# A change to a kernel

A Trainium2 kernel in raw Bass. Each change is traced through the code before it is run; then its result is given, and at the end why.

## The inputs

From the reference program:

~~~python
D_MODEL = 2048
BATCH = 1
SEQ = 256
DEPTH = 1
CTX_LEN = 256
GRID_W = 64
N_DIR = 2
D_MIX = D_MODEL
SSD_WIDTH = D_MIX // 2
GDN_WIDTH = D_MIX - SSD_WIDTH
SSD_HEAD_DIM = 64
SSD_HEADS = SSD_WIDTH // SSD_HEAD_DIM
SSD_GROUPS = 2
SSD_HEADS_PER_GROUP = SSD_HEADS // SSD_GROUPS
SSD_STATE = 128
SSD_CONV_DIM = SSD_WIDTH + 2 * SSD_GROUPS * SSD_STATE
GDN_HEAD_DIM = 128
GDN_HEADS = GDN_WIDTH // GDN_HEAD_DIM
GDN_CONV_DIM = 3 * GDN_WIDTH
CONV_K = 5
CHUNK = 128
EPS = 1e-6
OFF_XBC = D_MIX
OFF_DT = OFF_XBC + SSD_CONV_DIM
OFF_QKV = OFF_DT + N_DIR * SSD_HEADS
OFF_BETA = OFF_QKV + GDN_CONV_DIM
OFF_ALPHA = OFF_BETA + N_DIR * GDN_HEADS
IN_DIM = OFF_ALPHA + N_DIR * GDN_HEADS
DEPTH_2 = 2
ATTN_WIDTH = D_MODEL // 2
CONV_WIDTH = D_MODEL - ATTN_WIDTH
N_HEADS = 8
HEAD_DV = ATTN_WIDTH // N_HEADS
HEAD_DK = HEAD_DV // 2
N_CONV_GROUPS = 8
CONV_K_2 = 3
D_FF = 4 * D_MODEL
NUM_BUCKETS = 32
MAX_DISTANCE = 128
MAX_EXACT = NUM_BUCKETS // 2
Q_BLOCK = 128
NEG = -1e30
def setup_inputs(seed=0):
    out = dict(first_inputs(seed))
    for name, value in second_inputs(seed + 1).items():
        if name != "x":
            out[name + "_2"] = value
    return out
def setup_inputs(seed=0):
    import zlib
    import numpy as np
    out = dict(_drawn_inputs(seed))
    spreads = {}
    factors = {'conv_ssd_b': 4.064,
     'ssd_d': 2.739,
     'gdn_norm_w': 3.864,
     'q_norm_g_2': 7.083,
     'k_norm_g_2': 5.802,
     'lambda_q1_2': 2.673,
     'subln_g_2': 4.763}
    for name, (base, spread) in spreads.items():
        noise = np.random.default_rng([zlib.crc32(name.encode()), seed]).standard_normal(out[name].shape)
        drawn = base * np.exp(spread * noise) if base else spread * noise
        out[name] = jnp.asarray(drawn.astype(out[name].dtype))
    for name, factor in factors.items():
        out[name] = (out[name] * factor).astype(out[name].dtype)
    return out
~~~

## The kernel

This version passes the check below. Parts that the changes do not touch are left out, as marked.

~~~python
import math
import numpy as np
import concourse.bass as bass
from concourse import mybir
from contextlib import ExitStack
F32 = mybir.dt.float32
F32R = mybir.dt.float32r
ACT = mybir.ActivationFunctionType
ALU = mybir.AluOpType
AX = mybir.AxisListType
ds = bass.ds
P = 128
D = 2048
KT = D // P
L = 256
T = 512
# ... lines 17 to 19 left out
TS = 8
# ... lines 21 to 25 left out
HEADS = 8
DK = 64
BUCKETS = 32
LAYERS = 2
LOG_EXP = "natural_log_exp_and_others"
FQ = 4
N_GATE = 16
U_ADA = 0
U_SMALL = 48 - N_GATE
U_GDN = U_SMALL + 1
U_BC = U_GDN + 4 * HG
U_SSD = U_BC + 4
U_WOUT = U_SSD + 2 * TS
U_LAYER = U_WOUT + KT
N_IN2 = 6 * HEADS
N_LAYER = N_IN2 + KT + 2 * FQ * KT
# ... lines 42 to 50 stand in the diff
N_CONST = KEEP + (6 + 2 * LEVELS) * P
DIST = 384
PAR, _at = {}, 0
for _name, _w in (("c", 2 * KT), ("b_ada", 48), ("pre", KT), ("post", KT), ("conv_ssd", 12 * TAPS), ("bias_ssd", 12),
# ... lines 55 to 73 left out
    def put(name, k, a):
        at = CONST[name] + k * P
        out[:, at:at + P] = a
# ... lines 77 to 106 left out
def stream_row(n):
    if not isinstance(n, int):
        return n + N_GATE
    return ada_group(n // 4) * 4 + n % 4 if n < U_SMALL else n + N_GATE
class Unit:
    def __init__(self, c, i=0, groups=1):
        self.c, self.i, self.groups = c, i, groups
# ... lines 114 to 121 stand in the diff
    def __init__(self, eng, sem):
        self.eng, self.sem, self.base, self.n = eng, sem, 0, 0
    def begin(self, i, per, start=0):
        self.before, self.per = self.base + self.n, per
        self.base, self.n = i * per + (self.before - start * per), 0
    def end(self, turns):
        assert self.n == self.per, f"{self.n} counted instructions in a turn, not {self.per}"
        self.base, self.n = self.before + turns * self.per, 0
    def add(self, instruction):
        instruction.then_inc(self.sem, 1)
        self.n += 1
    def wait(self):
        self.eng.wait_ge(self.sem, self.base + self.n)
    def link(self, instruction):
        self.add(instruction)
        self.wait()
def build(nc, stream, x_dram, const_dram, bucket_dram, par_dram, rel_dram, out_dram, scratch):
    ctx = ExitStack()
    with ctx:
# ... lines 141 to 143 left out
        top = {"at": 0}
        def put(name, cols, dt=F32, at=None):
            if at is None:
                at = top["at"]
                top["at"] = at + 4 * cols
            assert at + 4 * cols <= 4 * 53200, (name, at + 4 * cols - 4 * 53200)
            assert at % 32 == 0, (name, at)
            return nc.alloc_sbuf_tensor_at(name, [P, cols], dt, offset=ARENA0 + at)
        ARENA0 = nc.sbuf_base - 4 * 53200
# ... lines 153 to 170 stand in the diff
        wk_s = put("wk_s", TS * 80)
        scans = top["at"]
        xr = put("xr", KT * T)
        xsq = put("xsq", 2 * T)
# ... lines 175 to 177 left out
        c4 = put("c4", 4 * KT, F32R)
# ... lines 179 to 213 left out
        s_M = put("s_M", 8 * P)
        s_C = put("s_C", 8 * P)
# ... lines 216 to 232 stand in the diff
        b_v = put("b_v", L)
        b_vt = put("b_vt", L)
# ... lines 235 to 244 left out
        psum = [ctx.enter_context(nc.psum_tensor(f"bank{k}", [P, 512], F32)) for k in range(8)]
# ... lines 246 to 248 left out
        def par(name, k=0, w=1):
            at = PAR[name][0]
            return pars[:, ds(at + k, w)] if not isinstance(k, int) else pars[:, at + k:at + k + w]
        IDENT, ONES = K("ident"), K("ones")
        EPS_C, QS_C, ONE_C, ZERO_C = (cols[:, k:k + 1] for k in range(4))
        raw_ready = [sem(f"raw_ready{r}") for r in range(RAW)]
        ld_x = [sem(f"ld_x{r}") for r in range(4)]
        gate_in = [sem(f"gate_in{r}") for r in range(2)]
        hi_ready, lo_ready, unit_done = sem("hi_ready"), sem("lo_ready"), sem("unit_done")
        names = """ld_par ld_masks ld_rel cols_set c_silu c_ready sq0 sq0_used x_sq x_sq_used ss1 rs1_ready coef_set shift_set
# ... lines 259 to 264 left out
            y_mm tile_done grp_sq grp_ss grp_rs y_hi y_ready mo_ready acc_ready turned_ready flip_mm flip_read
            rel_mm rel_copy rel_out x_loaded ss_mm rs_ready h_f32 h_hi_ready h_ready2 lam_e lam_d qk_sq rs_qk
            qk_ready qk_ss score_mm v_ready vt_mm vt_ready gates_ready sc_ready p_exp p_ready pt_mm pt_ready
            av_mm av_sq av_ss av_rs attn_f32 attn_hi conv_f32 conv_hi yt_ready sx_upd relu_ready sq_relu hi_relu
            mlp_ready x_final out_done rel_set bias_ready dve_own act_own pool_own""".split()
# ... lines 270 to 284 stand in the diff
                if comes and k in comes[1]:
                    pe.wait_ge(comes[0], comes[1][k])
                wh, wl = (w[u.slot][:, k * P:(k + 1) * P] for w in (w_hi, w_lo))
                pe.matmul(acc, wh, lo[:, k, 0:n], start=(k == first), stop=False)
                pe.matmul(acc, wl, hi[:, k, 0:n], start=False, stop=False)
                last = pe.matmul(acc, wh, hi[:, k, 0:n], start=False, stop=(k == final))
            if part[1] == KT:
                last.then_inc(unit_done, 1)
        u_hi3, u_lo3 = (a[:].rearrange("p (k t) -> p k t", t=T) for a in (a_hi, a_lo))
        y_hi3, y_lo3 = (a[:, 0:KT * L].rearrange("p (k t) -> p k t", t=L) for a in (a_hi, a_lo))
# ... lines 295 to 298 left out
        def d3(ap, n):
            return ap.rearrange("p (a b) -> p a b", b=n)
# ... lines 301 to 311 left out
        def tiles(eng, g, per, body, own=None):
            if g == 0:
                with eng.Fori(0, 2) as i:
                    if own:
                        own.begin(i, per)
                    for t in range(2):
                        body(i, t, True)
                if own:
                    own.end(2)
            else:
                for t in range(4, TS):
                    body(0, t, t + 1 < TS)
        def pairs(eng, head, per=0, own=None):
            head(0, 0)
            head(0, 1)
            with eng.Fori(1, HEADS // 2) as i:
                if own:
                    own.begin(i, per, 1)
                head(i, 0)
                head(i, 1)
            if own:
# ... lines 333 to 354 stand in the diff
                             d3(x_res[:, q * 4 * L:(q + 1) * 4 * L], L)).then_inc(S["out_done"], 16)
            sp.wait_ge(S["out_done"], 64)
            sp.wait_ge(S["rel_out"], 32)
        @block.gpsimd
        def _(pool):
            own = Chain(pool, S["pool_own"])
            pool.dma_start(relb[0:BUCKETS, :], rel_dram).then_inc(S["ld_rel"], 16)
            pool.dma_start(onehot[0:BUCKETS + 1, :], bucket_dram).then_inc(S["ld_rel"], 16)
            pool.memset(relb[BUCKETS:BUCKETS + 1, :], -BIG).then_inc(S["rel_set"], 1)
# ... lines 364 to 368 left out
            pool.wait_ge(S["ss1"], 1)
# ... lines 370 to 374 left out
            with pool.Fori(0, HG) as i:
                pool.wait_ge(S["s_ready"], i * 6 + 1)
                pool.tensor_copy(g_w[:], wk_g[:, ds(i * 48, 48)]).then_inc(S["gw_ready"], 1)
                pool.wait_ge(S["l_ready"], i + 1)
                for level in range(LEVELS):
# ... lines 380 to 383 left out
                    for d in range(2):
                        m = pool.tensor_tensor(d3(g_M[level % 2][:, d * 512:d * 512 + 512], P),
                                               d3(g_L[:, d * 512:d * 512 + 512], P),
                                               over(K("level", d * LEVELS + level), 4), ALU.mult)
# ... lines 388 to 427 stand in the diff
                            for j in range(4):
# ... lines 429 to 435 left out
        def _(pe):
            mm = pe.matmul
# ... lines 438 to 441 left out
            def turn(bank, tiles, at=0):
# ... lines 443 to 447 left out
            pe.wait_ge(S["ld_par"], 32)
# ... lines 449 to 458 stand in the diff
                if g >= 2:
                    pe.wait_ge(S["shift_set" if g % 2 else "coef_set"], g // 2)
                for j in range(4):
                    at = ada_group(g) * 8 + j * 2
# ... lines 463 to 478 stand in the diff
            def first_unit(j):
                unit_mm(pe, Unit(U_GDN + j), u_hi3, u_lo3, T if j in (1, 2) else L)
            unit_mm(pe, Unit(U_SMALL), u_hi3, u_lo3, T, comes=(S["u_ready"], {k: k + 1 for k in range(KT)}))
            first_unit(0)
            pe.wait_ge(S["sm_beta"], 1)
            turn(2, [sm_e[:, c * P:(c + 1) * P] for c in range(C)]).then_inc(S["sm_turned"], 1)
# ... lines 485 to 490 left out
            mm(d3(psum[4][:, 0:192], 48), ONES, log, start=True, stop=True).then_inc(S["sm_sums"], 1)
            first_unit(2)
            first_unit(3)
            def head(i, more):
# ... lines 495 to 503 left out
                mm(psum[3][:, 0:L], ONES, g_X[:, T:T + L], start=True, stop=True).then_inc(S["g_ss"], 1)
# ... lines 505 to 532 left out
                turn(2, kn).then_inc(S["nw_mm"], 1)
                turn(3, [g_v[:, c * P:(c + 1) * P] for c in range(C)]).then_inc(S["nw_mm"], 1)
# ... lines 535 to 541 left out
                for step in range(4):
# ... lines 543 to 559 left out
                    for d in range(2):
# ... lines 561 to 564 left out
                        if step < 3:
                            mm(psum[2 + d][:, 0:P], g_ke[:, b * P:(b + 1) * P], v, start=True, stop=True).then_inc(S["s_mm"], 1)
# ... lines 567 to 572 left out
                mm(psum[5][:, 0:L], ONES, g_X[:, 0:L], start=True, stop=True).then_inc(S["oss"], 1)
# ... lines 574 to 589 left out
            for g in range(2):
                def tile(i, t, more):
# ... lines 592 to 599 left out
                    turn(2, [s_x[t % 2][:, c * P:(c + 1) * P] for c in range(C)]).then_inc(S["s_tok"], 1)
# ... lines 601 to 605 left out
                                          s_de[:, (d * 4 + c) * P:(d * 4 + c + 1) * P]) for c in ORDER[d][0:3]])
# ... lines 607 to 619 stand in the diff
                        for c in range(2):
                            o = psum[7][e * 64:e * 64 + 64, c * P:(c + 1) * P]
                            for d in range(2):
# ... lines 623 to 626 left out
                                m = mm(o, s_H[:, s:s + 64], s_C[:, b * P:(b + 1) * P], start=False, stop=(d == 1),
                                       skip_group_check=True)
# ... lines 629 to 636 left out
            for j in range(4):
                unit_mm(pe, Unit(U_WOUT + j), y_hi3, y_lo3, L, None if j else quarters)
            pe.wait_ge(S["turned_ready"], 16)
            for k in range(8):
# ... lines 641 to 649 stand in the diff
                        pe.wait_ge(S["x_sq"], k + 1)
                        mm(psum[2][:, 0:L], ONES, (n_sq, n_acc)[k % 2][:], start=(k == 0), stop=(k == KT - 1)
                           ).then_inc(S["x_sq_used" if k < KT - 1 else "ss_mm"], 1)
                    return
# ... lines 654 to 659 stand in the diff
                normed = (S["h_ready2"], {2 * k: 2 * l * 8 + k + 1 for k in range(8)})
                def at(i, j, n=1, k=1):
                    return i * (2 * n) + ((l * HEADS + j) * n + k)
                def turn_p(i, j):
                    pe.wait_ge(S["p_ready"], at(i, j))
                    turn(6, [b_s[:, L:L + P], b_s[:, 0:P], b_s[:, P:L]]).then_inc(S["pt_mm"], 1)
                def p_times_v(i, j):
# ... lines 667 to 669 left out
                    mm(psum[7][:, P:L], b_vt[:, P:L], b_pt[:, L:L + P], start=False, stop=True,
                       skip_group_check=True).then_inc(S["av_mm"], 1)
                def squares_sum(i, j):
                    pe.wait_ge(S["av_sq"], at(i, j))
                    mm(psum[7][:, L:2 * L], ONES, b_os[:], start=True, stop=True).then_inc(S["av_ss"], 1)
                def head(i, j):
# ... lines 676 to 685 left out
                    mm(psum[2][:], K("blk"), b_qs[:], start=True, stop=True).then_inc(S["qk_ss"], 1)
# ... lines 687 to 696 left out
                    turn(5, [b_v[:, 0:P], b_v[:, P:L]]).then_inc(S["vt_mm"], 1)
# ... lines 698 to 702 left out
                order = [k for k in range(KT) if k != HEADS - 1] + [HEADS - 1]
# ... lines 704 to 722 left out
        def _(act):
            own = Chain(act, S["act_own"])
            f = act.activation
            def root(out, in_, tmp, scale, last, bias=None):
                own.link(f(tmp, in_, ACT.Ln, bias=EPS_C, scale=scale))
                f(out, tmp, ACT.Exp, bias=ZERO_C if bias is None else bias, scale=-0.5).then_inc(S[last], 1)
            act.dma_start(keep[:], const_dram[:, 0:KEEP]).then_inc(S["ld_par"], 16)
            act.dma_start(pars[:, 0:N_PAR], par_dram).then_inc(S["ld_par"], 16)
            def padded(u, j):
                v = u.ahead(j)
                act.wait_ge(unit_done, v.n + 1)
# ... lines 734 to 746 left out
            def head(i, more):
# ... lines 748 to 752 left out
                act.wait_ge(unit_done, z.n + 1)
# ... lines 754 to 782 left out
                for step in range(4):
                    for d in range(2):
                        act.wait_ge(S["vn_mm"], i * 8 + (2 * step + d + 1))
                        act.copy(g_vn[:, d * P:(d + 1) * P], psum[6 + d][:, 0:P]).then_inc(S["vn_ready"], 1)
                    if more and step < 3:
                        silu(i, 1, step)
                    if step == 2:
                        f(gate, gate, ACT.Silu)
                act.wait_ge(S["o_mm"], i + 1)
                f(g_X[:, 0:L], psum[4][:, 0:L], ACT.Square).then_inc(S["osq_ready"], 1)
                act.preload_act_table_set(LOG_EXP)
# ... lines 794 to 811 stand in the diff
            act.dma_start(scratch[0], by_dist[0:16, :]).then_inc(S["rel_out"], 16)
            def modulation_row(g):
                act.wait_ge(unit_done, 4 * g + 4)
                act.copy(mrow[g % 2][0:4, :], psum[6 + g % 2][0:4, :]).then_inc(S["mrow_ready"], 1)
            def high(k):
                act.wait_ge(S["u_f32"], k + 1)
                act.wait_ge(S["shift_set"], k // 4 + 1)
                for v in range(2):
# ... lines 820 to 827 stand in the diff
                if n >= 12 and n % 8 >= 4:
# ... lines 829 to 836 left out
            f(sm_e[:], sm_e[:], ACT.Ln, bias=ONE_C).then_inc(S["sm_soft"], 1)
# ... lines 838 to 843 left out
            act.copy(tm[:], psum[2][:]).then_inc(S["tm_ready"], 1)
# ... lines 845 to 861 left out
            for j in range(4):
                u = Unit(U_BC + j)
                act.wait_ge(unit_done, u.n + 1)
# ... lines 865 to 876 left out
            def tile_in(i, t):
                u = Unit(U_SSD + 2 * t, i)
                act.wait_ge(unit_done, u.n + 1)
                bank = psum[u.bank]
                act.copy(rows4(s_pad[:, 2:PADW]), d3(bank[:, 0:L], ROW))
                act.copy(s_pad[:, PADW:PADW + L], bank[:, L:T]).then_inc(S["sx_pad"], 1)
# ... lines 883 to 887 left out
                f(out[:, L:T], s_acc[:, 264:520], ACT.Silu, bias=b).then_inc(S["sx_ready"], 1)
                u = u.ahead(1)
                act.wait_ge(unit_done, u.n + 1)
# ... lines 891 to 897 left out
            act.copy(s_cb[:], psum[4][:]).then_inc(S["bc_tok"], 1)
            for g in range(2):
# ... lines 900 to 908 left out
                f(s_M[:], x_res[:, g * 4 * L:(g + 1) * 4 * L], ACT.Square).then_inc(S["grp_sq"], 1)
# ... lines 910 to 912 left out
            for q in range(4):
                act.copy(a_hi[:, q * 1024:(q + 1) * 1024], x_res[:, q * 1024:(q + 1) * 1024]).then_inc(S["y_hi"], 1)
            act.wait_ge(S["y_ready"], 4)
            act.dma_start(d3(x_res[:], L), x_dram[:, 0:L].rearrange("(k p) t -> p k t", p=P)).then_inc(S["x_loaded"], 16)
            def projected4(i):
                for j in range(4):
                    u = Unit(U_WOUT + j, i)
                    act.wait_ge(unit_done, u.n + 1)
                    act.copy(mo[:, ds(i * (4 * L) + j * L, L)], psum[u.bank][:, 0:L]).then_inc(S["mo_ready"], 1)
                    split_act(act, u.ahead(2))
            projected4(0)
            for k in range(8):
                act.wait_ge(S["flip_mm"], k + 1)
                act.copy(bias[:, k * 512:(k + 1) * 512], psum[2 + k % 6][:]).then_inc(S["flip_read"], 1)
            act.wait_ge(S["flip_read"], 8)
            act.dma_start(scratch[1], bias[:]).then_inc(S["rel_out"], 16)
# ... lines 929 to 939 left out
            def norm_hi(e):
                for g in range(8):
                    act.wait_ge(S["h_f32"], e * 8 + g + 1)
                    act.copy(h_hi[:, g * T:(g + 1) * T], hbuf[:, (g % 2) * T:(g % 2) * T + T]).then_inc(S["h_hi_ready"], 1)
            norm_root(0)
            act.wait_ge(S["lam_d"], 1)
            f(small[:, 20:24], small[:, 16:20], ACT.Exp).then_inc(S["lam_e"], 1)
            for l in range(LAYERS):
# ... lines 948 to 951 left out
                if l:
                    act.dma_start(bias[:], scratch[1]).then_inc(S["bias_ready"], 16)
                def at(i, j):
                    return i * 2 + (l * HEADS + j + 1)
                def pt_copy(i, j):
                    act.wait_ge(S["pt_mm"], at(i, j))
                    act.copy(b_pt[:], psum[6][:, 0:3 * P]).then_inc(S["pt_ready"], 1)
# ... lines 959 to 964 left out
                def av_hi(i, j):
                    act.wait_ge(S["attn_f32"], at(i, j))
                    act.copy(a_hi[:, ds(i * (2 * L) + j * L, L)], b_o[:]).then_inc(S["attn_hi"], 1)
                def head(i, j):
                    last = None if isinstance(i, int) and i + j == 0 else (i, j - 1)
                    u = Unit(base + 6 * j, i, 3)
                    def projected(m):
                        act.wait_ge(unit_done, u.ahead(m).n + 1)
# ... lines 973 to 979 left out
                    act.copy(b_v[:], projected(2)).then_inc(S["v_ready"], 1)
# ... lines 981 to 990 left out
                    act.copy(b_vt[:], psum[5][:, 0:L]).then_inc(S["vt_ready"], 1)
# ... lines 992 to 997 left out
                    act.copy(b_ci[:], projected(5)).then_inc(S["gates_ready"], 1)
# ... lines 999 to 1001 left out
                    act.copy(a_hi[:, ds(tile + HEADS * L, L)], b_co[:]).then_inc(S["conv_hi"], 1)
# ... lines 1003 to 1012 left out
                for kind, q in MLP_ORDER:
                    def turn_(i, j):
                        u = Unit(c + j, i)
                        if kind == "up":
                            at = (l * FQ + q) * KT + j + 1
                            act.wait_ge(unit_done, u.n + 1)
# ... lines 1019 to 1022 left out
                            act.copy(a_hi[:, ds(tile, L)], hbuf[:, (2 + j % 2) * L:(3 + j % 2) * L]).then_inc(S["hi_relu"], 1)
# ... lines 1024 to 1028 left out
        def _(dve):
            own = Chain(dve, S["dve_own"])
            tt, ts, stt = dve.tensor_tensor, dve.tensor_scalar, dve.scalar_tensor_tensor
# ... lines 1032 to 1041 left out
                     lambda k: par("conv_gdn", i * TAPS + ((j * HG + h) * TAPS + k))).then_inc(S["conv_done"], 1)
            dve.wait_ge(S["c_silu"], 1)
# ... lines 1044 to 1051 stand in the diff
                tt(d3(mods[:, x], 2), d3(psum[3][:, x], 2), bc(par("b_ada", 16 + 4 * p, 4), 2), ALU.add).then_inc(S["coef_set"], 1)
                dve.wait_ge(S["coef_set"], p + 1)
                own.link(stt(d3(coef[:, 8 * p:8 * p + 8], 2), d3(mods[:, x], 2), 1.0, bc(par("pre", 4 * p, 4), 2),
                             ALU.add, ALU.mult))
            def shifts(p):
                dve.wait_ge(S["ada_cols"], 2 * p + 2)
                x = slice(8 * p, 8 * p + 8)
                tt(d3(mods[:, x], 2), d3(psum[5][:, x], 2), bc(par("b_ada", 4 * p, 4), 2), ALU.add).then_inc(S["shift_set"], 1)
# ... lines 1060 to 1065 left out
            def low(k):
                dve.wait_ge(S["u_hi"], k + 1)
                for v in range(2):
# ... lines 1069 to 1076 stand in the diff
                    coefs(n // 8)
                if n % 8 == 3 and n > 8:
                    shifts(n // 8 - 1)
                if n >= 8 and n % 8 < 4 and n < U_SMALL:
# ... lines 1081 to 1088 left out
            dve.wait_ge(unit_done, U_SMALL + 1)
            ts(sm[:], psum[0][:], par("sign"), par("dt_bias"), ALU.mult, ALU.add).then_inc(S["sm_lin"], 1)
# ... lines 1091 to 1094 left out
            ts(sm_e[:], sm[:], gmul[:, 1:2], None, ALU.mult).then_inc(S["sm_mul"], 1)
# ... lines 1096 to 1105 left out
            tt(gend[:], gtot[:], gcum[:], ALU.subtract).then_inc(S["sm_cum"], 1)
# ... lines 1107 to 1135 left out
            def head(i, more):
# ... lines 1137 to 1149 left out
                tt(g_k[:], g_k[:], g_M[0][:, 0:T], ALU.mult).then_inc(S["kn_ready"], 1)
# ... lines 1151 to 1201 left out
                tt(z, z, g_vn[:], ALU.mult).then_inc(S["head_done"], 1)
# ... lines 1203 to 1217 left out
                     lambda k: par("conv_ssd", (8 + j) * TAPS + k)).then_inc(S["bc_conv"], 1)
            def conv_tile(i, t):
# ... lines 1220 to 1239 stand in the diff
            for g in range(2):
                def tile(i, t, more):
# ... lines 1242 to 1250 left out
                    split_dve(dve, u.ahead(3))
                    dve.wait_ge(S["s_tok"], i * 2 + (t + 1))
# ... lines 1253 to 1259 stand in the diff
                    for d in range(2):
                        own.add(dve.tensor_copy(s_H[:, d * 3 * P:(d * 3 + 1) * P], psum[5 + d][:, 0:P]))
                    for n in (1, 2):
                        own.wait()
# ... lines 1264 to 1282 left out
                        conv_tile(i, t + 1)
                    dve.wait_ge(S["y_mm"], i * 2 + (t + 1))
# ... lines 1285 to 1297 stand in the diff
                x = slice(q * 1024, (q + 1) * 1024)
                tt(a_lo[:, x], x_res[:, x], a_hi[:, x], ALU.subtract).then_inc(S["y_ready"], 1)
            lam = d3(par("lam", 0, LAYERS * 4 * DK), DK)
            own.link(tt(d3(b_s[:, 0:4 * DK], DK), lam[:, 0:8:2], lam[:, 1:8:2], ALU.mult))
# ... lines 1302 to 1314 stand in the diff
                own.add(stt(hbuf[:, (k % 4) * L:(k % 4 + 1) * L], mo[:, k * L:(k + 1) * L], small[:, k:k + 1], n_rs[:],
                            ALU.mult, ALU.mult))
            gated(0)
            for k in range(KT):
                own.wait()
# ... lines 1320 to 1322 left out
                tt(x, x, hbuf[:, (k % 4) * L:(k % 4 + 1) * L], ALU.add).then_inc(S["sx_upd"], 1)
# ... lines 1324 to 1343 left out
            for l in range(LAYERS):
                base = U_LAYER + l * N_LAYER
                dve.wait_ge(S["sx_upd"], (2 * l + 1) * KT)
# ... lines 1347 to 1355 left out
                def attn_low(i, j):
                    dve.wait_ge(S["attn_hi"], at(i, j))
                    y = ds(i * (2 * L) + j * L, L)
                    tt(a_lo[:, y], b_o[:], a_hi[:, y], ALU.subtract).then_inc(S["yt_ready"], 1)
                def head(i, j):
# ... lines 1361 to 1381 left out
                    own.wait()
# ... lines 1383 to 1401 left out
                    tt(b_co[:], b_co[:], b_gb[:], ALU.mult).then_inc(S["conv_f32"], 1)
# ... lines 1403 to 1405 left out
                    tt(a_lo[:, y], b_co[:], a_hi[:, y], ALU.subtract).then_inc(S["yt_ready"], 1)
# ... lines 1407 to 1409 left out
                def add_to_x(i, c, j, signal):
                    u = Unit(c + j, i)
                    dve.wait_ge(unit_done, u.n + 1)
# ... lines 1413 to 1449 left out
def kernel(**inputs):
# ... lines 1451 to 1459 left out
    small = np.concatenate([w_in[:, dt:qkv], w_in[:, alpha:alpha + 16], none, w_in[:, beta:beta + 16], none,
# ... lines 1461 to 1477 left out
    stream = np.concatenate(parts)
# ... lines 1479 to 1482 left out
    def par(name, v):
        at, w = PAR[name]
        assert v.shape == (P, w), (name, v.shape)
        pars[:, at:at + w] = v
# ... lines 1487 to 1525 left out
~~~

## The check

Each version is built for the chip and then run in the instruction-level simulator with its race detector on. The run must end, and the outputs must be finite and agree with the reference within bounds. A version can fail by a data race, a semaphore race, a deadlock, NaN or inf, wrong values, a read of memory that it has not written, or a refusal by the build. The simulator fills memory that was never written with NaN and refuses most reads of bytes that still belong to an earlier tile.

## Change 1, to the kernel above

~~~diff
--- before.py
+++ after.py
@@ -42,9 +42,12 @@
 N_SEQ = U_LAYER + LAYERS * N_LAYER
 N_UNITS = N_SEQ + N_GATE
 RAW = 4
+SKEW = 48
 SPL = 2
 PAIRS = 4
 GATE_ROW = 32
+NATIVE = tuple(n for n in range(U_SMALL) if n % 4 == 2)
+SPLIT = [n for n in range(U_SMALL + SPL) if n not in NATIVE]
 CONST = {"ident": 0, "ones": P, "flip": 2 * P, "blk": 3 * P, "sel": 4 * P}
 KEEP = 4 * P + 8
 CONST.update({"tri": KEEP, "pos": KEEP + 2 * P, "neg": KEEP + 4 * P, "level": KEEP + 6 * P})
@@ -114,8 +117,15 @@
         self.n = c + i * (4 * groups)
         self.raw = c % RAW
         self.turn = c // RAW + i * groups
-        self.slot = c % SPL
         self.bank = c % 2
+        early = c < U_SMALL + SPL and c in SPLIT
+        order = SPLIT.index(c) if early else c - len(NATIVE)
+        self.slot = order % SPL
+        self.split = self.n - (c - order) + 1
+        if early:
+            self.frees = SPLIT[order - SPL] + 1 if order >= SPL else None
+        else:
+            self.frees = self.n - SPL + 1
     def ahead(self, k):
         return Unit(self.c + k, self.i, self.groups)
 class Chain:
@@ -153,18 +163,20 @@
         raw = [put(f"raw{r}", D) for r in range(RAW)]
         w_hi = [put(f"w_hi{s}", D, F32R) for s in range(SPL)]
         w_lo = [put(f"w_lo{s}", D, F32R) for s in range(SPL)]
+        top["at"] += 4 * SKEW
         a_hi = put("a_hi", KT * T, F32R)
         a_lo = put("a_lo", KT * T, F32R)
+        cs = put("cs", 2 * KT)
+        top["at"] += 4 * (P - SKEW - 2 * KT)
         X_RES = top["at"]
         x_res = put("x_res", KT * L)
-        relb = put("relb", 16, at=4 * (RAW * D + 2 * SPL * D + 2 * KT * T))
-        onehot = put("onehot", DIST, at=4 * (RAW * D + 2 * SPL * D + 2 * KT * T + 16))
-        by_dist = put("by_dist", DIST, at=4 * (RAW * D + 2 * SPL * D + 2 * KT * T + 16 + DIST))
+        relb = put("relb", 16, at=4 * (RAW * D + 2 * SPL * D + P + 2 * KT * T))
+        onehot = put("onehot", DIST, at=4 * (RAW * D + 2 * SPL * D + P + 2 * KT * T + 16))
+        by_dist = put("by_dist", DIST, at=4 * (RAW * D + 2 * SPL * D + P + 2 * KT * T + 16 + DIST))
         keep = put("keep", KEEP)
         pars = put("pars", (N_PAR + 7) // 8 * 8)
         mods = put("mods", 96)
         cols = put("cols", 8)
-        cs = put("cs", 2 * KT)
         shared = top["at"]
         masks = put("masks", N_CONST - KEEP)
         wk_g = put("wk_g", HG * 48)
@@ -216,17 +228,17 @@
         s_H = put("s_H", 6 * P)
         s_y = put("s_y", L)
         s_r = put("s_r", L)
-        gate_raw = [put("gate_raw0", 1024, at=shared + 4 * 6 * P), put("gate_raw1", 1024)]
-        gate_acc = put("gate_acc", 512, at=shared + 4 * (6 * P + 1024))
         top["at"] = shared
         h_hi = put("h_hi", KT * L, F32R)
         turned = put("turned", KT * L, at=shared)
         h_lo = put("h_lo", KT * L, F32R)
         mo = put("mo", KT * L, at=shared + 4 * KT * L)
-        bias = put("bias", 2 * HEADS * L, at=4 * (RAW * D + 2 * SPL * D + KT * L))
+        bias = put("bias", 2 * HEADS * L, at=4 * (RAW * D + 2 * SPL * D + SKEW + KT * L))
         n_sq, n_acc, n_ln, n_rs = (put(n, L) for n in ("n_sq", "n_acc", "n_ln", "n_rs"))
         hbuf = put("hbuf", 4 * L)
         small = put("small", 64)
+        gate_raw = [put(f"gate_raw{k}", D, at=4 * (RAW * D + 2 * SPL * D + SKEW + KT * T + KT * L + k * D)) for k in range(2)]
+        gate_acc = put("gate_acc", 4 * 512, at=top["at"])
         b_qk = put("b_qk", 2 * L)
         b_qs = put("b_qs", 2 * L)
         b_rs = put("b_rs", 2 * L)
@@ -270,15 +282,15 @@
         S = {n: sem(n) for n in names}
         def split_act(act, u):
             act.wait_ge(raw_ready[u.raw], (u.turn + 1) * 16)
-            if u.c >= SPL:
-                act.wait_ge(unit_done, u.n - SPL + 1)
+            if u.frees is not None:
+                act.wait_ge(unit_done, u.frees)
             act.copy(w_hi[u.slot][:], raw[u.raw][:]).then_inc(hi_ready, 1)
         def split_dve(dve, u):
-            dve.wait_ge(hi_ready, u.n + 1)
+            dve.wait_ge(hi_ready, u.split)
             dve.tensor_tensor(w_lo[u.slot][:], raw[u.raw][:], w_hi[u.slot][:], ALU.subtract).then_inc(lo_ready, 1)
         def unit_mm(pe, u, hi, lo, n, comes=None, order=None, part=(0, KT)):
             if part[0] == 0:
-                pe.wait_ge(lo_ready, u.n + 1)
+                pe.wait_ge(lo_ready, u.split)
             acc = psum[u.bank][:, 0:n]
             first, final = (order[0], order[-1]) if order else (0, KT - 1)
             for k in order or range(*part):
@@ -333,22 +345,30 @@
                 own.end(HEADS // 2 - 1)
         @block.sync
         def _(sp):
-            def load(n, r, wait):
-                if wait is not None:
-                    sp.wait_ge(lo_ready, wait)
+            def load(n, r):
                 at = stream_row(n)
                 sp.dma_start(raw[r][:], stream[ds(at, 1) if not isinstance(at, int) else slice(at, at + 1)]
                              .rearrange("a p m -> p (a m)")).then_inc(raw_ready[r], 16)
+            def free(n):
+                if n in NATIVE:
+                    sp.wait_ge(unit_done, n + 1)
+                else:
+                    sp.wait_ge(lo_ready, Unit(n).split)
+            for n in range(RAW):
+                load(n, n)
             for r in range(4):
                 sp.dma_start(d3(xr[:, r * 4 * T:(r + 1) * 4 * T], T),
                              x_dram[r * 512:(r + 1) * 512, :].rearrange("(k p) t -> p k t", p=P)).then_inc(ld_x[r], 16)
-            for n in range(U_SMALL + RAW):
-                load(n, n % RAW, n - RAW + 1 if n >= RAW else None)
+            for n in range(RAW, U_SMALL + RAW):
+                free(n - RAW)
+                load(n, n % RAW)
             with sp.Fori(U_SMALL // RAW + 1, N_SEQ // RAW) as i:
                 for r in range(RAW):
-                    load(i * RAW + r, r, i * RAW + (r - RAW + 1))
+                    sp.wait_ge(lo_ready, i * RAW + (r - RAW + 1 - len(NATIVE)))
+                    load(i * RAW + r, r)
             for n in range(N_SEQ // RAW * RAW, N_SEQ):
-                load(n, n % RAW, n - RAW + 1)
+                sp.wait_ge(lo_ready, n - RAW + 1 - len(NATIVE))
+                load(n, n % RAW)
             for q in range(4):
                 sp.wait_ge(S["x_final"], 4 * (q + 1))
                 sp.dma_start(out_dram[q * 512:(q + 1) * 512, :].rearrange("(k p) t -> p k t", p=P),
@@ -388,40 +408,50 @@
                     m.then_inc(S["m_ready"], 1)
             leave(pool, 1)
             pool.memset(s_pad[:], 0.0).then_inc(S["pads_set"], 1)
-            def gate_load(i, t, h):
-                row = i * 4 + (GATE_ROW + t * 2 + h // 2)
-                src = stream[ds(row, 1) if not isinstance(row, int) else slice(row, row + 1), :,
-                             (h % 2) * 1024:(h % 2 + 1) * 1024]
-                pool.dma_start(gate_raw[h % 2][:], src.rearrange("a p m -> p (a m)")).then_inc(gate_in[h % 2], 16)
             for g in range(2):
                 def columns_of(i, t, more):
                     pool.wait_ge(S["h_ready"], i * 2 + (t + 1))
                     pool.tensor_copy(s_w[:], wk_s[:, ds(i * 160 + t * 80, 80)]).then_inc(S["sw_ready"], 1)
-                    for h in range(4):
-                        if not (isinstance(i, int) and t < 4) and not (t == 0 and h < 2):
-                            pool.wait_ge(S["gate_used"], i * 8 + (t * 4 + h - 1))
-                        gate_load(i, t, h)
                 tiles(pool, g, 0, columns_of)
             leave(pool, 2)
+            def gate_load(i, j):
+                row = i * 2 + (GATE_ROW + j)
+                src = stream[ds(row, 1) if not isinstance(row, int) else slice(row, row + 1)]
+                pool.dma_start(gate_raw[j % 2][:], src.rearrange("a p m -> p (a m)")).then_inc(gate_in[j % 2], 16)
+            gate_load(0, 0)
+            gate_load(0, 1)
             pool.wait_ge(S["rel_out"], 16)
             pool.dma_start(d3(turned[:], L), bass.AP(scratch[0].tensor, 0, [[1, P], [DIST, 2 * HEADS], [1, L]])
                            ).then_inc(S["turned_ready"], 16)
-            for e in range(1 + 2 * LAYERS):
-                if e == 1:
-                    continue
-                if e:
-                    pool.wait_ge(S["ss_mm"], e)
+            def mixed_square(i, j):
+                pool.wait_ge(S["mo_ready"], i * 2 + (j + 1))
+                tile = mo[:, ds(i * (2 * L) + j * L, L)]
+                own.link(pool.tensor_tensor(n_sq[:], tile, tile, ALU.mult))
+                own.link(pool.tensor_tensor(n_acc[:], n_acc[:], n_sq[:], ALU.add))
+            own.add(pool.memset(n_acc[:], 0.0))
+            with pool.Fori(0, KT // 2 - 1) as i:
+                own.begin(i, 4)
+                for j in range(2):
+                    pool.wait_ge(S["gate_used"], i * 2 + (j + 1))
+                    gate_load(i, j + 2)
+                    mixed_square(i, j)
+            own.end(KT // 2 - 1)
+            for j in range(2):
+                mixed_square(KT // 2 - 1, j)
+            pool.tensor_copy(n_sq[:], n_acc[:]).then_inc(S["acc_ready"], 1)
+            for e in range(2, 1 + 2 * LAYERS):
+                pool.wait_ge(S["ss_mm"], e)
                 own.add(pool.memset(n_acc[:], 0.0))
-                src, ready, at = (mo, S["mo_ready"], 0) if e == 0 else (x_res, S["sx_upd"], (e - 1) * KT)
+                ready, at = S["sx_upd"], (e - 1) * KT
                 with pool.Fori(0, KT) as i:
                     own.begin(i, 2)
                     pool.wait_ge(ready, i + (at + 1))
-                    tile = src[:, ds(i * L, L)]
+                    tile = x_res[:, ds(i * L, L)]
                     own.link(pool.tensor_tensor(n_sq[:], tile, tile, ALU.mult))
                     own.link(pool.tensor_tensor(n_acc[:], n_acc[:], n_sq[:], ALU.add))
                 own.end(KT)
                 pool.tensor_copy(n_sq[:], n_acc[:]).then_inc(S["acc_ready"], 1)
-                if e and e % 2 == 0:
+                if e % 2 == 0:
                     l = e // 2 - 1
                     for q in range(FQ):
                         with pool.Fori(0, KT // 4) as i:
@@ -449,10 +479,11 @@
             pe.wait_ge(S["ld_rel"], 32)
             pe.wait_ge(S["rel_set"], 1)
             mm(psum[5][0:16, 0:DIST], relb[0:BUCKETS + 1, :], onehot[0:BUCKETS + 1, :], start=True, stop=True).then_inc(S["rel_mm"], 1)
-            for k in range(KT):
-                pe.wait_ge(S["sq0"], k + 1)
-                m = mm(psum[4][:], ONES, xsq[:, (k % 2) * T:(k % 2 + 1) * T], start=(k == 0), stop=(k == KT - 1))
-                m.then_inc(S["sq0_used" if k < KT - 1 else "ss1"], 1)
+            def squares():
+                for k in range(KT):
+                    pe.wait_ge(S["sq0"], k + 1)
+                    m = mm(psum[4][:], ONES, xsq[:, (k % 2) * T:(k % 2 + 1) * T], start=(k == 0), stop=(k == KT - 1))
+                    m.then_inc(S["sq0_used" if k < KT - 1 else "ss1"], 1)
             pe.wait_ge(S["c_ready"], 1)
             def to_columns(g):
                 pe.wait_ge(S["mrow_ready"], g + 1)
@@ -463,16 +494,25 @@
                     m = mm(psum[3 + 2 * (g % 2)][:, at:at + 2], mrow[g % 2][0:4, j * P:(j + 1) * P], K("sel", 0, 2)[0:4, :],
                            start=True, stop=True)
                 m.then_inc(S["ada_cols"], 1)
+            def native(u, out, q):
+                pe.wait_ge(raw_ready[u.raw], (u.turn + 1) * 16)
+                for k in range(4):
+                    m = mm(out[0:2, :], cs[:, (q * 4 + k) * 2:(q * 4 + k) * 2 + 2], raw[u.raw][:, k * 512:(k + 1) * 512],
+                           start=False, stop=False)
+                m.then_inc(unit_done, 1)
+            def halves(u, out, q):
+                for w, ready in ((w_hi, hi_ready), (w_lo, lo_ready)):
+                    pe.wait_ge(ready, u.split)
+                    for k in range(4):
+                        m = mm(out[0:4, :], c4[:, (q * 4 + k) * 4:(q * 4 + k) * 4 + 4], w[u.slot][:, k * 512:(k + 1) * 512],
+                               start=(q + k == 0 and w is w_hi), stop=(q * 4 + k == 15 and w is w_lo))
+                m.then_inc(unit_done, 1)
             for g in range(2 * PAIRS):
                 for q in range(4):
                     u = Unit(4 * g + q)
-                    for w, ready in ((w_hi, hi_ready), (w_lo, lo_ready)):
-                        pe.wait_ge(ready, u.n + 1)
-                        for k in range(4):
-                            m = mm(psum[6 + g % 2][0:4, :], c4[:, (q * 4 + k) * 4:(q * 4 + k) * 4 + 4],
-                                   w[u.slot][:, k * 512:(k + 1) * 512],
-                                   start=(q + k == 0 and w is w_hi), stop=(q * 4 + k == 15 and w is w_lo))
-                    m.then_inc(unit_done, 1)
+                    (native if u.n in NATIVE else halves)(u, psum[6 + g % 2], q)
+                    if u.n == RAW - 1:
+                        squares()
                     if q == 2 and g:
                         to_columns(g - 1)
             to_columns(2 * PAIRS - 1)
@@ -607,13 +647,6 @@
                     m.then_inc(S["st_mm"], 1)
                     if more:
                         unit_mm(pe, nxt.ahead(1), u_hi3, u_lo3, L)
-                    if t % 2:
-                        pe.wait_ge(S["gate_used"], i * 8 + (t * 4 + 4))
-                        for j in range(4):
-                            at = L + 4 * (t // 2) + j
-                            m = mm(psum[7][:, ds(i * 4 + at, 1)] if not isinstance(i, int) else psum[7][:, at:at + 1],
-                                   gate_acc[:, j * P:(j + 1) * P], ONES[:, 0:1], start=True, stop=True, skip_group_check=True)
-                        m.then_inc(S["gate_mm"], 1)
                     pe.wait_ge(S["s_mc_ready"], i * 2 + (t + 1))
                     pe.wait_ge(S["h_ready"], i * 2 + (t + 2))
                     for e in range(2):
@@ -641,9 +674,17 @@
                 if k >= 6:
                     pe.wait_ge(S["flip_read"], k - 5)
                 mm(psum[2 + k % 6][:], K("flip"), turned[:, k * 512:(k + 1) * 512], start=True, stop=True).then_inc(S["flip_mm"], 1)
-            with pe.Fori(1, KT // 4) as i:
+            pe.wait_ge(S["flip_read"], 8)
+            def gate_columns(i):
+                pe.wait_ge(S["gate_used"], i * 4 + 4)
                 for j in range(4):
-                    unit_mm(pe, Unit(U_WOUT + j, i), y_hi3, y_lo3, L)
+                    at = i * 4 + j
+                    m = mm(psum[7][:, at:at + 1], gate_acc[:, at * P:(at + 1) * P], ONES[:, 0:1], start=True, stop=True, skip_group_check=True)
+                m.then_inc(S["gate_mm"], 1)
+            for i in range(KT // 4 - 1):
+                for j in range(4):
+                    unit_mm(pe, Unit(U_WOUT + 4 + j, i), y_hi3, y_lo3, L)
+                gate_columns(i)
             def norm_sums(e):
                 if e == 1:
                     for k in range(KT):
@@ -654,6 +695,7 @@
                 pe.wait_ge(S["acc_ready"], e + 1 - (e > 1))
                 mm(psum[2][:, 0:L], ONES, n_sq[:], start=True, stop=True).then_inc(S["ss_mm"], 1)
             norm_sums(0)
+            gate_columns(KT // 4 - 1)
             for l in range(LAYERS):
                 base = U_LAYER + l * N_LAYER
                 norm_sums(1 + 2 * l)
@@ -794,18 +836,19 @@
                 act.wait_ge(S["oss"], i + 1)
                 root(g_M[0][:, L:2 * L], psum[5][:, 0:L], g_M[0][:, 0:L], 1.0 / P, "o_rs")
             act.wait_ge(S["cols_set"], 1)
+            act.wait_ge(S["ld_par"], 32)
+            own.link(f(cs[:], par("c", 0, 2 * KT), ACT.Silu))
+            act.copy(d3(c4[:], 4)[:, :, 0:2], d3(cs[:], 2)).then_inc(S["c_silu"], 1)
+            for n in range(RAW):
+                if n not in NATIVE:
+                    split_act(act, Unit(n))
+            act.preload_act_table_set(LOG_EXP)
             for k in range(KT):
                 if k % 4 == 0:
                     act.wait_ge(ld_x[k // 4], 16)
                 if k >= 2:
                     act.wait_ge(S["sq0_used"], k - 1)
                 f(xsq[:, (k % 2) * T:(k % 2 + 1) * T], xr[:, k * T:(k + 1) * T], ACT.Square).then_inc(S["sq0"], 1)
-            act.wait_ge(S["ld_par"], 32)
-            own.link(f(cs[:], par("c", 0, 2 * KT), ACT.Silu))
-            act.copy(d3(c4[:], 4)[:, :, 0:2], d3(cs[:], 2)).then_inc(S["c_silu"], 1)
-            split_act(act, Unit(0))
-            split_act(act, Unit(1))
-            act.preload_act_table_set(LOG_EXP)
             act.wait_ge(S["ss1"], 1)
             root(rs1[:], psum[4][:], ln1[:], 1.0 / D, "rs1_ready")
             act.wait_ge(S["rel_copy"], 1)
@@ -820,8 +863,9 @@
                     x = slice(k * T + v * L, k * T + (v + 1) * L)
                     m = f(a_hi[:, x], xr[:, x], ACT.Identity, bias=mods[:, 2 * k + v:2 * k + v + 1])
                 m.then_inc(S["u_hi"], 1)
-            for n in range(2, U_SMALL + 2):
-                split_act(act, Unit(n))
+            for n in range(RAW, U_SMALL + 2):
+                if n not in NATIVE:
+                    split_act(act, Unit(n))
                 if n % 4 == 1 and n > 4:
                     modulation_row(n // 4 - 1)
                 k = (n - 12) // 8 * 4 + n % 4
@@ -1044,8 +1088,6 @@
             tt(d3(c4[:], 4)[:, :, 2:4], d3(cs[:], 2), d3(c4[:], 4)[:, :, 0:2], ALU.subtract).then_inc(S["c_ready"], 1)
             dve.wait_ge(S["rel_mm"], 1)
             dve.tensor_copy(by_dist[0:16, :], psum[5][0:16, 0:DIST]).then_inc(S["rel_copy"], 1)
-            split_dve(dve, Unit(0))
-            split_dve(dve, Unit(1))
             def coefs(p):
                 dve.wait_ge(S["ada_cols"], 2 * p + 1)
                 x = slice(32 + 8 * p, 40 + 8 * p)
@@ -1069,8 +1111,9 @@
                     x = slice(k * T + v * L, k * T + (v + 1) * L)
                     m = stt(a_lo[:, x], xr[:, x], mods[:, 2 * k + v:2 * k + v + 1], a_hi[:, x], ALU.add, ALU.subtract)
                 m.then_inc(S["u_ready"], 1)
-            for n in range(2, U_SMALL + 2):
-                split_dve(dve, Unit(n))
+            for n in range(U_SMALL + 2):
+                if n not in NATIVE:
+                    split_dve(dve, Unit(n))
                 if n == 7:
                     dve.wait_ge(S["rs1_ready"], 1)
                 if n % 8 == 7:
@@ -1220,20 +1263,6 @@
                 dve.wait_ge(S["sx_pad"], i * 2 + (t + 1))
                 conv(s_pad, s_acc, 520, lambda k: par("conv_ssd", i * (2 * TAPS) + (t * TAPS + k))).then_inc(S["sx_conv"], 1)
                 split_dve(dve, Unit(U_SSD + 2 * t + 2, i))
-            def gate_sums(i, t):
-                for h in range(4):
-                    dve.wait_ge(gate_in[h % 2], i * 64 + 16 * (2 * t + h // 2 + 1))
-                    for k in range(2):
-                        kt = (t % 2) * 8 + h * 2 + k
-                        w, c = gate_raw[h % 2][:, k * 512:(k + 1) * 512], cs[:, 2 * kt:2 * kt + 1]
-                        if kt == 0:
-                            m = ts(gate_acc[:], w, c, None, ALU.mult)
-                        else:
-                            m = stt(gate_acc[:], w, c, gate_acc[:], ALU.mult, ALU.add)
-                        if k == 0:
-                            own.link(m)
-                    m.then_inc(S["gate_used"], 1)
-                    dve.wait_ge(S["gate_used"], i * 8 + (4 * t + h + 1))
             dve.wait_ge(S["bc_ready"], 4)
             conv_tile(0, 0)
             dve.wait_ge(S["bc_tok"], 1)
@@ -1253,7 +1282,6 @@
                     for d in range(2):
                         m = tt(d3(s_de[:, d * T:(d + 1) * T], 64), d3(psum[2][:], 64), bc(s_w[:, 48 + d * 8:56 + d * 8], 64), ALU.mult)
                     m.then_inc(S["s_de_ready"], 1)
-                    gate_sums(i, t)
                     for d in range(2):
                         tt(d3(s_dt[:, d * L:(d + 1) * L], 64), d3(psum[2][:, 0:L], 64), bc(s_w[:, 32 + d * 8:36 + d * 8], 64), ALU.mult)
                     dve.wait_ge(S["st_mm"], i * 2 + (t + 1))
@@ -1285,13 +1313,11 @@
                     own.link(stt(s_y[:], s_x[t % 2][:, 0:L], par("skip", i * 2 + t), psum[7][:, 0:L], ALU.mult, ALU.add))
                     z = x_res[:, ds(i * (2 * L) + t * L, L)]
                     tt(z, z, s_y[:], ALU.mult).then_inc(S["tile_done"], 1)
-                tiles(dve, g, 2 * 15, tile, own)
+                tiles(dve, g, 2 * 11, tile, own)
                 dve.wait_ge(S["grp_rs"], g + 1)
                 for k in range(4):
                     x = x_res[:, (g * 4 + k) * L:(g * 4 + k + 1) * L]
                     stt(x, x, par("ssd_norm", g * 4 + k), s_y[:], ALU.mult, ALU.mult)
-            dve.wait_ge(S["gate_mm"], 4)
-            tt(mods[:, 64:96:2], psum[7][:, L:L + KT], par("b_ada", 32, KT), ALU.add)
             leave(dve, 2)
             for q in range(4):
                 dve.wait_ge(S["y_hi"], q + 1)
@@ -1302,13 +1328,28 @@
             dve.tensor_reduce(small[:, 16:20], d3(b_s[:, 0:4 * DK], DK), AX.X, ALU.add).then_inc(S["lam_d"], 1)
             dve.memset(b_cm[:, 0:1], 0.0).then_inc(S["mlp_ready"], 1)
             dve.memset(b_cm[:, 1:2], 0.0).then_inc(S["mlp_ready"], 1)
-            own.add(tt(small[:, 0:KT], mods[:, 64:96:2], par("post", 0, KT), ALU.mult))
             for l in range(LAYERS):
                 own.add(ts(small[:, 26 + l:27 + l], par("subln", l), 1.0 - lam_init(l), None, ALU.mult))
             with dve.Fori(0, KT // 4) as i:
+                own.begin(i, 12)
                 for j in range(4):
                     split_dve(dve, Unit(U_WOUT + j + 2, i))
-            own.wait()
+                    dve.wait_ge(gate_in[j % 2], i * 32 + 16 * (j // 2 + 1))
+                    acc = gate_acc[:, ds(i * 512, 512)]
+                    for k in range(4):
+                        w, c = gate_raw[j % 2][:, k * 512:(k + 1) * 512], cs[:, 2 * (4 * j + k):2 * (4 * j + k) + 1]
+                        if j + k == 0:
+                            m = ts(acc, w, c, None, ALU.mult)
+                        else:
+                            m = stt(acc, w, c, acc, ALU.mult, ALU.add)
+                        if k < 3:
+                            own.link(m)
+                    m.then_inc(S["gate_used"], 1)
+                    dve.wait_ge(S["gate_used"], i * 4 + (j + 1))
+            own.end(KT // 4)
+            dve.wait_ge(S["gate_mm"], 4)
+            own.link(tt(mods[:, 64:96:2], psum[7][:, 0:KT], par("b_ada", 32, KT), ALU.add))
+            own.link(tt(small[:, 0:KT], mods[:, 64:96:2], par("post", 0, KT), ALU.mult))
             dve.wait_ge(S["x_loaded"], 16)
             dve.wait_ge(S["rs_ready"], 1)
             def gated(k):
~~~

### Trace

1. The diff, hunk by hunk:
   - Constants: `SKEW`, `NATIVE` (n%4==2 below 32) and `SPLIT` (26 entries).
   - `Unit`: new `slot`, `split`, `frees`.
   - Layout: 48 columns of skew, `cs` after `a_lo`, 48 more columns; `relb`, `onehot`, `by_dist` and `bias` shifted; `gate_raw` and `gate_acc` moved.
   - Split helpers and `unit_mm` count in `u.split`.
   - SP: first four weight loads before x, then `free`.
   - Pool: gate loads move after `leave(pool, 2)`, joined with squares of `mo`.
   - PE: `squares()` after unit 3, `native`, `halves`; gate columns move from SSD to W_out, bank 7 columns 0:16.
   - ACT: silu and splits of units 0, 1, 3 before the x squares.
   - DVE: gate sums move to the W_out loop; `tiles` count goes from 30 to 22.

2. Unit numbers. `SPLIT` is 0,1,3,4,5,7,...,28,29,31,32,33.
   - Unit 3: order 2, slot 0, split 3, frees 1 (unit 0, slot 0).
   - Unit 4: order 3, slot 1, frees 2 (unit 1).
   - Unit 32: order 24, slot 0, split 25, frees 30 (unit 29, order 22, slot 0).
   - Unit 34: order 26, slot 0, split 27, frees 33 (unit 32).

   The seam agrees. `Unit(33, i)` with a moving i would keep `frees` at 32, but unit 33 is split in the prologue. The head-loop splits are in left-out lines; those printed look ahead from their unit.

3. SP ring. Does a native slot get reloaded under PE? Units 2, 6, ... sit in `raw[2]`. `free(2)` waits `unit_done` 3, which the last native matmul increments. PE waits `raw_ready[2]` at 16, then 32 for unit 6. In the loop at i=9, r=0 the wait is 36-3-8=25, the split of unit 32; the tail uses the same formula. Unit 34 needs `raw_ready[2]` at 144, its ninth load. Each load is released by its predecessor's reader.

4. Accumulation in bank 6 or 7. q=0 starts with `out[0:4]`; q=2 adds `cs` times raw in rows 0:2 with `start=False`; q=3 closes. The Trainium skill's PSUM page says a matmul without `first_mm` adds where the bit is set, and bits are per quadrant and column, so rows 0:2 add. Rows 0:1 take the whole product and rows 2:3 nothing from that unit; `sel` sums the rows. Both operands are fp32 in SBUF. `cs` reaches PE through `own.link`, `c_silu` and `c_ready`.

5. Could the start deadlock? ACT splits 0 and 1; unit 3 needs `unit_done` 1. PE unit 0 needs `c_ready`, `hi_ready` 1 and `lo_ready` 1. DVE gives `c_ready`, waits `rel_mm` (issued by PE before), then splits 0, 1, 3. PE runs 0 to 3, then `squares()`. ACT's k=2 square waits for `sq0_used` 1, which now comes. DVE waits at split 4 for `hi_ready` 4, which ACT gives after `ss1`, `rs1` and `rel_copy`; DVE gave `rel_copy` earlier. DVE at n=7 takes `rs1_ready` and `ada_cols` 1: PE reaches `to_columns(0)` after unit 6, and ACT wrote `mrow` at n=5. At n=11 `shifts(0)` needs PE after unit 10, available. At n=14 ACT runs `high(2)` with no split; its `shift_set` 1 came at n=11. Every step advances.

6. Bank reuse. Unit 8 starts bank 6 again after PE passed `to_columns(0)`, which waited for ACT's copy of that bank. Bank 4 is used only by the squares here. Both orders hold.

7. Addresses in columns. `a_hi` starts at 16432, `a_lo` at 24624, `cs` at 32816, x_res at 32896. The shifted `relb` starts at 16384+128+16384=32896. `bias` starts at 16432+4096 and ends at 24624. `gate_raw0` starts at 24624+4096=28720, `gate_raw1` at 30768 and ends at 32816, exactly where `cs` begins. `y_lo3` uses only the lower half of `a_lo`; the old `u_lo` half is dead after `leave(pool, 2)`, whose body is left out. Skew offsets are multiples of 32 bytes.

8. Does `gate_acc`, 2048 columns wide, cover `b_s` or the zeroed columns of `b_cm`? After it come `b_qk`, `b_qs`, `b_rs` (512 each), `b_v` and `b_vt` (256 each): 2048 in all. The zeroed pads lie beyond. Those five buffers are written in attention, after PE passed the gate columns. Peak growth outside this region is 96 columns, 384 bytes; that total cannot be formed from printed lines.

9. Gate loads and sums. Pool preloads rows 32 and 33; trip 0 loads 34 and 35 after `gate_used` 1 and 2; trip 6 loads 46 and 47 after 13 and 14. DVE waits i\*32+16 for j=0,1 and i\*32+32 for j=2,3; at i=3, j=3 that is 128, the eighth load of that buffer. Old row t\*2+h//2 held `kt`=4\*(row%4)+k; the new `4*j+k` matches. DVE links 3 per j, 12 per trip, and the final op is waited through `gate_used`. In the old `tiles` four links a tile came from `gate_sums`; 15-4=11.

10. W_out cycle. DVE step s splits W_out unit s+2, then waits for load s. Load s needs `gate_used` s-1 and, by pool order, `mo_ready` s-2. Step 5 needs W_out unit 2 projected. PE `gate_columns(0)` after unit 7 needs step 3: split of unit 5, whose ACT copy needs unit 3. Flips need `turned`, whose DMA pool issues before its loop. `gate_columns(3)` follows `norm_sums(0)`, which needs 16 projections and pool's squares; pool needs only `gate_used` 14. DVE then waits `gate_mm` 4, four increments. No cycle.

11. Bank 7 in W_out. Flip k=5 writes bank 7 and ACT reads it; PE waits `flip_read` 8 before any gate column. DVE reads columns 0:16 only after `gate_mm` 4. The engines never meet there.

12. Pool squares. memset is one count, then two links per tile, 4 per trip, seven trips, then tiles 14 and 15 with `mo_ready` 15 and 16. The first link waits the memset. `acc_ready` rises once as before, so later counts of `e + 1 - (e > 1)` stand. `small[:, 0:KT]` is linked before `gated(0)`.

13. Weighing. No fault follows from the printed lines. The riskiest new access is PE reading `raw[2]` directly, closed by `sp.wait_ge(unit_done, n + 1)`; next is `gate_acc` over the attention buffers, closed by the sum of exactly 2048 columns. Residual doubt lies in the unseen space total, the two-row write inside a four-row group and the left-out head splits. The forecast is a pass.

Verdict before the run: it passes the check (chance of passing: 83 in 100).

### Result

The version passed the check. It also gave the right result on a Trainium2 chip.

## Why change 1 passed

A near version was refused by the build:

~~~text
AssertionError: a register-held lhsT / LDWEIGHTS address is not supported with float32 operands
  line 1565, in kernel: build(nc, *handles, out, scratch)
  line 465, in build: @block.tensor
  line 688, in _: gate_columns(i)
  line 682, in gate_columns: m = mm(psum[7][:, ds(at, 1) if not isinstance(at, int) else slice(at, at + 1)],
~~~

From that version to this one:

~~~diff
--- before.py
+++ after.py
@@ -680,8 +680,7 @@
                 for j in range(4):
                     at = i * 4 + j
-                    m = mm(psum[7][:, ds(at, 1) if not isinstance(at, int) else slice(at, at + 1)],
-                           gate_acc[:, ds(i * 512 + j * P, P)], ONES[:, 0:1], start=True, stop=True, skip_group_check=True)
+                    m = mm(psum[7][:, at:at + 1], gate_acc[:, at * P:(at + 1) * P], ONES[:, 0:1], start=True, stop=True, skip_group_check=True)
                 m.then_inc(S["gate_mm"], 1)
-            with pe.Fori(0, KT // 4 - 1) as i:
+            for i in range(KT // 4 - 1):
                 for j in range(4):
                     unit_mm(pe, Unit(U_WOUT + 4 + j, i), y_hi3, y_lo3, L)
~~~

The place that could most easily have broken is the operand address in `gate_columns`. The new `gate_acc` is 4 * 512 columns wide, so the stationary operand's start depends on the trip. In this version the caller is `for i in range(KT // 4 - 1):`, a Python loop of three trips, and the fourth call is `gate_columns(KT // 4 - 1)`. So `gate_acc[:, at * P:(at + 1) * P]` is a constant address for each `at` from 0 to 15.

The near version had `with pe.Fori(0, KT // 4 - 1) as i:` and took `gate_acc[:, ds(i * 512 + j * P, P)]`, which puts the address in a register. `gate_acc` has the default dtype F32, and the build refused: "a register-held lhsT / LDWEIGHTS address is not supported with float32 operands". That rule comes from the message.

The kernel before the change had a register-held output column in bank 7, `ds(i * 4 + at, 1)`, but its lhsT `gate_acc[:, j * P:(j + 1) * P]` was fixed, so it built.

The other new fp32 matmuls, in `native`, take `cs` at Python indices. The counts hold too: `gate_mm` rises four times for `dve.wait_ge(S["gate_mm"], 4)`, and `pe.wait_ge(S["flip_read"], 8)` clears bank 7 first.

The trace in hindsight. The forecast was right. Steps 3, 5, 9 and 10 carry it: the release of `raw[2]`, the start order, the gate load counts and the absence of a cycle. Recounting gives the same 26 split units, wait of 25 at i=9, 128 for the last gate load, 12 links a trip and 2048 columns under `gate_acc`. The trace did not test whether the lhsT address in `gate_columns` is static, the one point where the near version failed. The pass settles the space total, the two-row write inside the four-row group and the left-out head splits. Step 7 rested in part on the left-out body of `leave(pool, 2)`, and step 2 on the left-out head splits.

To carry over. When a float32 stationary operand becomes indexed by a loop variable on the tensor engine, check whether the loop is a Python `range` or a `Fori`: the build refuses a register-held lhsT address for float32, though it accepted a register-held output column with a fixed lhsT.
